# A change to a kernel

A Trainium2 kernel in raw Bass. Each change is traced through the code before it is run; then its result is given, and at the end why.

## The inputs

From the reference program:

~~~python
D_MODEL = 1024
BATCH = 1
SEQ = 256
DEPTH = 1
HEAD_DIM = 64
D_MIX = D_MODEL
GDN_HEADS = (D_MIX // 2) // HEAD_DIM
GDN_WIDTH = GDN_HEADS * HEAD_DIM
SWA_Q_HEADS = (D_MIX - GDN_WIDTH) // HEAD_DIM
SWA_KV_HEADS = 2
SWA_GROUP = SWA_Q_HEADS // SWA_KV_HEADS
SWA_WIDTH = SWA_Q_HEADS * HEAD_DIM
SWA_KV_WIDTH = SWA_KV_HEADS * HEAD_DIM
WINDOW = 128
CONV_WIDTH = 4
CHUNK = 64
D_FF = ((8 * D_MODEL // 3 + 255) // 256) * 256
PROJ_WIDTH = 4 * GDN_WIDTH + 2 * GDN_HEADS + SWA_WIDTH + 2 * SWA_KV_WIDTH
EPS = 1e-6
DEPTH_2 = 2
N_MIXERS = 2
N_HEADS = 16
HEAD_DIM_2 = D_MODEL // N_HEADS
CONV_WIDTH_2 = 3
BRANCHES = ((128, 1), (512, 4), (2048, 16))
NUM_BUCKETS = 32
MAX_DISTANCE = 2048
D_FF_2 = ((8 * D_MODEL // 3 + 255) // 256) * 256
NEG_INF = -1e30
_drawn_inputs = setup_inputs
def setup_inputs(seed=0):
    out = dict(first_inputs(seed))
    for name, value in second_inputs(seed + 1).items():
        if name != "x":
            out[name + "_2"] = value
    return out
def setup_inputs(seed=0):
    import zlib
    import numpy as np
    out = dict(_drawn_inputs(seed))
    spreads = {}
    factors = {'q_norm_w': 3.393, 'k_norm_w': 3.835, 'rel_bias_2': 3.025, 'sinks': 6.881}
    for name, (base, spread) in spreads.items():
        noise = np.random.default_rng([zlib.crc32(name.encode()), seed]).standard_normal(out[name].shape)
        drawn = base * np.exp(spread * noise) if base else spread * noise
        out[name] = __import__('jax').numpy.asarray(drawn.astype(out[name].dtype))
    for name, factor in factors.items():
        out[name] = (out[name] * factor).astype(out[name].dtype)
    return out
~~~

## The kernel

This version passes the check below. Parts that the changes do not touch are left out, as marked.

~~~python
from contextlib import ExitStack
import numpy as np
import concourse.bass as bass
from concourse import mybir
F32, F32R = mybir.dt.float32, mybir.dt.float32r
ALU, ACT, AX = mybir.AluOpType, mybir.ActivationFunctionType, mybir.AxisListType
P = 128
T = 256
TT = T // P
HALF = P // 2
D = 1024
KD = D // P
FF = 2816
JF = FF // 256
HD = 64
EPS = 1e-6
BIG = 1e30
# ... lines 18 to 24 stand in the diff
EARLY_BLOCKS = 1
W_IN, W_OUT = 0, 11
FFN_BASE = [15, 64, 113]
CONV_BASE, CONV_OUT = 48, 60
QKV_BASE, ATT_OUT = 97, 109
N_WEIGHTS = 146
MOD_START = (0, 8, 16, 20, 24)
# ... lines 32 to 38 stand in the diff
STREAM_ORDER += list(zip([r for r in range(N_WEIGHTS + MOD_TOTAL) if r not in {q for q, _, _ in STREAM_ORDER}],
                         ["mod"] * MOD_TOTAL, range(MOD_TOTAL)))
STREAM_ORDER.sort()
GATES_LAST = {6: 8, 7: 9, 8: 10, 9: 6, 10: 7}
ROW_OF = {(kind, n): r for r, kind, n in STREAM_ORDER}
LOADS = [(kind, n, ROW_OF[kind, GATES_LAST.get(n, n) if kind == "w" else n])
         for _, kind, n in STREAM_ORDER if kind == "w" or n >= MOD_START[1]]
LOAD_AT = {(kind, n): i for i, (kind, n, _) in enumerate(LOADS)}
# ... lines 47 to 50 left out
def gate_block(f, j):
    return FFN_BASE[f] + max(3 * j - 1, 0)
def down_block(f, j):
    return FFN_BASE[f] + 3 * j + (4 if j < JF - 1 else 2)
def steps_of_pe():
    at, n = {}, 0
    for w in range(FFN_BASE[0]):
        n += 1
        at[w] = n
    for f, (mixer, count) in enumerate(((CONV_BASE, 16), (QKV_BASE, 16), (N_WEIGHTS, 0))):
        for j in range(JF):
# ... lines 62 to 64 left out
            at[gate_block(f, j)] = at[gate_block(f, j) + 1] = n
# ... lines 66 to 69 left out
        at[down_block(f, JF - 1)] = n
# ... lines 71 to 75 left out
BY_FEATURES = ((0, 0), (0, 1), (1, 0), (1, 1))
BY_TOKENS = ((0, 0), (1, 0), (0, 1), (1, 1))
ROWED = (0, 1, 2, 4)
def slots():
    at = {w: w % 3 for w in range(FFN_BASE[0])}
    for f, mixer in enumerate((CONV_BASE, QKV_BASE, N_WEIGHTS)):
        for j in range(JF):
            at[gate_block(f, j)] = 3 * (j % 2)
            at[gate_block(f, j) + 1] = 3 * (j % 2) + 1
            at[down_block(f, j)] = 2 if j < JF - 1 else 3
# ... lines 86 to 94 left out
    out, at = {}, 0
# ... lines 96 to 105 left out
BIG_INDEX = {n: i for i, (n, _) in enumerate(BIG_LIST)}
BIG_BANKS = [0, 1, 2] * 2 + [0, 1] + [3, 2, 0, 1] * 3 + [3, 2, 0] + [1, 0, 2, 1]
def big_reads(upto, engine):
    return sum(e == engine for _, e in BIG_LIST[:upto + 1])
class Semaphores:
    def __init__(self, new):
# ... lines 112 to 131 left out
        self.mod_ready = new("mod_ready")
        self.dve_step = new("dve_step")
# ... lines 134 to 152 left out
        self.x_ready = new("x_ready")
# ... lines 154 to 157 left out
        self.rstd_ready = new("rstd_ready")
        self.t_ready = new("t_ready")
# ... lines 160 to 209 left out
        self.o_copied = new("o_copied")
# ... lines 211 to 250 left out
def build(nc, stream, x_in, consts_in, vectors_in, gab_in, t5_onehot, t5_log, rel_bias, out):
    t5_scratch = nc.dram_tensor("t5_scratch", (16, 384), F32, kind="Internal")
    with ExitStack() as ctx:
# ... lines 254 to 265 left out
        zero_r = sb("zero_r", [P, 512], F32R)
# ... lines 267 to 272 left out
        a2 = sb("a2", [P, 8])
# ... lines 274 to 294 left out
        with ExitStack() as one:
# ... lines 296 to 303 left out
            inv_b = p1("inv_b", [P, 4 * 4 * P])
# ... lines 305 to 318 left out
            os_ = p1("out_stat", [P, 3, TT * 8])
            rb = p1("rel_bias_sb", [32, 16])
            c_columns = p1("c_columns", [P, 8, 32])
        sc1 = nt[:, 0:6, :].rearrange("p a b -> p (a b)").rearrange("p (h c) -> p h c", h=4)
        eg = pT1[:, :, :].rearrange("p a b -> p (a b)")[:, 0:512].rearrange("p (a b) -> p a b", a=4)
        flat = lambda b: b.rearrange("p a b -> p (a b)")
# ... lines 325 to 331 stand in the diff
        t5r = XT[0:16, 1, 0:384]
        DT = X
        kT, qT, kbT = kqb[:, 0:4, :], kqb[:, 4:8, :], kqb[:, 8:12, :]
        head_sq = [X[:, w, :] for w in range(4)] + [qkT[:, w, :] for w in range(3)]
        vT = inv_p[:, 0:1024].rearrange("p (a b) -> p a b", a=4)
        pad = inv_p[:, 1024:1024 + 2 * 259].rearrange("p (a b) -> p a b", a=2)
        cacc = XT[:, 0, :]
        u0, vn, r1 = inv_b[:, 0:512], inv_b[:, 512:1024], inv_b[:, 1024:1536]
        S1 = inv_b[:, 1536:1792]
# ... lines 341 to 343 left out
        sc_other = inv_b[:, 320:1856].rearrange("p (h c) -> p h c", h=4)
        soft_other = inv_b[:, 1856:1904].rearrange("p (a b) -> p a b", a=6)
# ... lines 346 to 370 left out
        B = [ctx.enter_context(nc.psum_tensor(f"bank{i}", [P, 512], F32)) for i in range(4, 8)]
# ... lines 372 to 425 left out
        def _(sp):
            def load(i):
                if i >= RING:
                    kind, n, _ = LOADS[i - RING]
# ... lines 430 to 460 left out
        def _(pool):
            pool.memset(c_columns[:, :, :], 0.0).then_inc(s.pool_zeroed, 1)
            pool.memset(zero_r[:, :].bitcast(F32), 0.0).then_inc(s.pool_zeroed, 1)
# ... lines 464 to 502 left out
            pool.wait_ge(s.x_ready, 8)
# ... lines 504 to 509 left out
        def _(act):
# ... lines 511 to 521 left out
            def hi(w):
                r = weight_load(w)
                act.wait_ge(raw_landed[r % RING], (r // RING + 1) * 16)
                if FORMER[w] is not None:
                    act.wait_ge(s.block_used, STEP[FORMER[w]])
                act.activation(high_of(w), raw_of(r), ACT.Copy).then_inc(s.hi_ready, 1)
            def squares(n):
                link(act.activation(root_tmp[:, :], ones, ACT.Sqrt))
                for m in range(KD):
                    if n:
                        act.wait_ge(s.x_ready, 8 * (n - 1) + m + 1)
# ... lines 533 to 538 stand in the diff
                if n in (2, 4):
                    act.wait_ge(s.rstd_ready, ROWED.index(n) + 1)
                    act.activation(rrow[:, :], B[3][:, 256:512], ACT.Copy).then_inc(s.row_copied, 1)
            def h_high(n, ks=range(KD)):
                for k in ks:
                    act.wait_ge(s.t_ready, 8 * n + k + 1)
# ... lines 545 to 565 left out
            hi(1)
# ... lines 567 to 580 left out
            for w in range(6):
                hi(w + 2)
# ... lines 583 to 608 left out
            hi(8)
# ... lines 610 to 613 left out
            hi(9)
# ... lines 615 to 617 left out
            hi(10)
# ... lines 619 to 630 left out
            hi(11)
# ... lines 632 to 671 left out
            for gi in range(4):
                act.wait_ge(s.xtr_ready, gi + 1)
                act.activation(X[:, gi, :].rearrange("p (i lo hi) -> p i lo hi", lo=4, hi=32),
                               big(f"tr{gi}")[:, :].rearrange("p (i hi lo) -> p i lo hi", lo=4, hi=32), ACT.Copy).then_inc(s.x_copied, 1)
            for l in range(1, NEXP):
# ... lines 677 to 683 left out
                if l == 3:
                    exps(1, sc_other, range(2))
                    hi(12)
# ... lines 687 to 699 left out
            hi(13)
# ... lines 701 to 707 left out
            for par in range(2):
                rows = slice(64 * par, 64 * par + 64)
                act.activation(oT[rows, :, 0:P], B[2 + par][rows, :].rearrange("p (a b) -> p a b", a=4), ACT.Copy).then_inc(s.o_copied, 1)
# ... lines 711 to 713 left out
            for par in range(2):
                rows = slice(64 * par, 64 * par + 64)
                act.activation(oT[rows, :, P:T], B[par][rows, :].rearrange("p (a b) -> p a b", a=4), ACT.Copy).then_inc(s.o_copied, 1)
            act.wait_ge(s.o_copied, 4)
            act.activation(osq, oT, ACT.Square).then_inc(s.o_squared, 1)
            act.wait_ge(s.o_inv, 1)
            act.activation(os_[:, 2, :], os_[:, 1, :], ACT.Sqrt).then_inc(s.o_rms, 1)
            for i in range(2):
                act.wait_ge(s.o_gated, i + 1)
# ... lines 723 to 729 stand in the diff
                    act.wait_ge(s.hid_ready, TT * (JF * f + j - 1) + t + 1)
                act.activation(sg[:, T * t:T * t + T], B[t][:, 0:256], ACT.Silu,
                               scale=rms[:, t:t + 1] if f else 1.0).then_inc(s.silu_ready, 1)
            def hid_high(f, j):
                act.wait_ge(s.ht_ready, JF * f + j + 1)
                act.activation(hid_parts(j)[0].rearrange("p a b -> p (a b)"), B[2][:, :], ACT.Copy).then_inc(s.hid_hi_ready, 1)
# ... lines 736 to 744 left out
            def turn(n):
                link(act.activation(root_tmp[:, :], ones, ACT.Sqrt))
                for k in range(KD):
                    act.wait_ge(s.x_turned, 4 * (n - 2) + k // 2 + 1)
                    act.activation(normed(n)[0][:, k, :], turned(n, k), ACT.Identity, scale=norm_scale[n][:, k:k + 1]).then_inc(s.h_hi_ready, 1)
                    if k == 3:
                        for i in range(3):
                            square_piece(n, i, *BY_FEATURES[i])
                square_piece(n, 3, *BY_FEATURES[3])
                root(n)
            def ffn(f, following):
# ... lines 756 to 758 left out
                    squares(1)
                    root(1)
                    h_high(1)
                for j in range(JF):
                    if j:
# ... lines 764 to 777 stand in the diff
                    silu(f, j, 1)
                    if f != 1 and j in (8, 9):
                        spread(f, j - 8)
                    if j == JF - 1 and following:
                        hi(following + 1)
                    if j:
                        hid_high(f, j)
                if following:
                    hi(following + 2)
            ffn(0, CONV_BASE)
            turn(2)
            for i in range(4):
                w = CONV_BASE + 3 * i
                if i == 0:
                    hi(w + 3)
                hi(w + 4)
                hi(w + 5)
                hi(w + 6)
                act.wait_ge(s.by_ready, i + 1)
                act.activation(o_hi[:, 2 * i:2 * i + 2, :], yb, ACT.Copy).then_inc(s.by_hi, 1)
            hi(FFN_BASE[1])
            hi(FFN_BASE[1] + 1)
# ... lines 800 to 802 left out
            for i in range(5):
                w, a = QKV_BASE + 3 * i, i + 1
                if i == 0:
                    hi(w + 3)
                if i < 4:
                    hi(w + 4)
                if i:
                    exps(a, sc2)
                if i < 4:
                    hi(w + 5)
                    hi(w + 6)
# ... lines 814 to 819 left out
            hi(FFN_BASE[2])
            hi(FFN_BASE[2] + 1)
# ... lines 822 to 834 left out
        def _(dve):
# ... lines 836 to 840 left out
            def lo(w):
                dve.wait_ge(s.hi_ready, w)
                dve.tensor_tensor(low_of(w), raw_of(weight_load(w)), high_of(w), ALU.subtract).then_inc(s.lo_ready, 1)
            def accumulate(m):
                r = mod_load(m)
                part = max(i for i in range(4) if MOD_START[i] <= m)
                k = m - MOD_START[part]
                mod_acc = mod_accs[part]
                dve.wait_ge(raw_landed[r % RING], 16 * (r // RING + 1))
                if k:
                    dve.wait_ge(s.mod_accumulated, m - MOD_START[1])
                if part < 2:
                    new = mod_acc_first if k < FIRST_BLOCKS else mod_acc
                    old = mod_acc_first if k <= FIRST_BLOCKS else mod_acc
                    if k == 0:
                        dve.tensor_scalar(new, raw[:, r % RING, :], c_act[:, 0:1], None, ALU.mult).then_inc(s.mod_accumulated, 1)
                    else:
                        dve.scalar_tensor_tensor(out=new, in0=raw[:, r % RING, :], scalar=c_act[:, k:k + 1],
                                                 in1=old, op0=ALU.mult, op1=ALU.add).then_inc(s.mod_accumulated, 1)
                    return
                lower, upper = raw[:, r % RING, 0:BLOCK // 2], raw[:, r % RING, BLOCK // 2:]
                if k == 0:
                    link(dve.tensor_scalar(mod_acc, lower, c_act[:, 0:1], None, ALU.mult))
                else:
                    link(dve.scalar_tensor_tensor(out=mod_acc, in0=lower, scalar=c_act[:, 2 * k:2 * k + 1],
                                                  in1=mod_acc, op0=ALU.mult, op1=ALU.add))
                dve.scalar_tensor_tensor(out=mod_acc, in0=upper, scalar=c_act[:, 2 * k + 1:2 * k + 2],
                                         in1=mod_acc, op0=ALU.mult, op1=ALU.add).then_inc(s.mod_accumulated, 1)
            def modulation(part):
                dve.wait_ge(s.mod_summed, part)
                m0 = MOD_COLS[part] // P
                n = (16, 16, 8, 8)[part]
                b0 = V_AT["b_ada"][0] + m0
                ins = dve.tensor_tensor(mods[:, m0:m0 + n], mod_bank[part][:, 480:480 + n], vec[:, b0:b0 + n], ALU.add)
                if part % 2 == 0:
                    link(ins)
                    ins = dve.scalar_tensor_tensor(out=a2[:, :], in0=mods[:, 32:40], scalar=1.0, in1=vecs("norm2"),
                                                   op0=ALU.add, op1=ALU.mult)
                ins.then_inc(s.mod_ready, 1)
# ... lines 880 to 889 left out
            def first_scales(half):
                c, at = slice(4 * half, 4 * half + 4), 480 + 8 * half
                dve.wait_ge(s.rows_summed, 2 * half + 1)
                link(dve.tensor_tensor(a1[:, c], STAT[:, at:at + 4], b_scale[:, c], ALU.add))
                dve.tensor_tensor(a1[:, c], a1[:, c], vecs("norm1")[:, c], ALU.mult).then_inc(s.mod_ready, 1)
            def first_shifts(half):
                c, at = slice(4 * half, 4 * half + 4), 484 + 8 * half
                dve.wait_ge(s.rows_summed, 2 * half + 2)
                dve.tensor_tensor(mods[:, c], STAT[:, at:at + 4], vecs("b_ada")[:, c], ALU.add).then_inc(s.mod_ready, 1)
# ... lines 899 to 904 stand in the diff
                                             in1=rstd, op0=ALU.mult, op1=ALU.mult).then_inc(s.t_ready, 1)
                def low(k):
                    dve.wait_ge(s.h_hi_ready, 8 + k + 1)
                    dve.scalar_tensor_tensor(out=normed(1)[1][:, k, :], in0=nt[:, k, :], scalar=shift2[:, k:k + 1],
                                             in1=normed(1)[0][:, k, :], op0=ALU.add, op1=ALU.subtract).then_inc(s.h_lo_ready, 1)
                for k in range(KD):
                    scaled(k)
                    if k >= 1:
                        low(k - 1)
                low(KD - 1)
            def residual(last):
                for m in range(KD):
                    if m < KD - 2:
# ... lines 918 to 923 stand in the diff
            dve.wait_ge(s.c_act, 2)
            link(dve.tensor_scalar(qk_w[:, :], vecs("qn_w"), HD ** -0.5, None, ALU.mult))
            link(dve.tensor_copy(sink2[:, :, 0], vecs("sinks")))
            link(dve.tensor_copy(sink2[:, :, 1], vecs("sinks")))
            link(dve.tensor_scalar(b_scale[:, :], vecs("b_ada")[:, 8:16], 1.0, None, ALU.add))
            inverse_mean(0)
# ... lines 930 to 948 left out
            lo(1)
# ... lines 950 to 958 left out
            for w in range(6):
# ... lines 960 to 964 left out
                lo(w + 2)
# ... lines 966 to 1020 left out
            lo(8)
            at = MOD_START[1]
            accumulate(at)
# ... lines 1024 to 1027 left out
            lo(9)
# ... lines 1029 to 1038 left out
            accumulate(at)
            at += 1
            lo(10)
            accumulate(at)
# ... lines 1043 to 1061 left out
                wait_big(f"G{gi}")
                big_read(f"G{gi}", dve.tensor_tensor(four(DT[:, gi, :]), four(big(f"G{gi}")[:, :]),
                                                     Gcol.unsqueeze(2).broadcast_to([P, 4, P]), ALU.subtract))
                wait_read(f"G{gi}")
                dve.tensor_tensor(four(DT[:, gi, :]), four(DT[:, gi, :]), future.unsqueeze(1).broadcast_to([P, 4, P]),
                                  ALU.add).then_inc(s.d_shifted, 1)
# ... lines 1068 to 1073 stand in the diff
                big_read(f"kk{gi}", dve.tensor_tensor(AT[:, gi, :], big(f"kk{gi}")[:, :], DT[:, gi, :], ALU.mult))
            dve.wait_ge(s.head_sums, 2)
            link(dve.tensor_scalar(ss[:, 0, :], STAT[:, 96:116], 1.0 / HD, EPS, ALU.mult, ALU.add))
            dve.reciprocal(ss[:, 1, :], ss[:, 0, :]).then_inc(s.head_inv, 1)
            for gi in range(4):
                wait_big(f"qk{gi}")
# ... lines 1080 to 1092 left out
            for _ in range(EARLY_BLOCKS):
                accumulate(at)
                at += 1
            lo(W_OUT)
# ... lines 1097 to 1136 left out
            for l in range(1, NEXP):
# ... lines 1138 to 1155 left out
                if l == 4:
                    softmax_div(0, sc1)
                    lo(W_OUT + 1)
                if l == 5:
                    softmax_inverse(1)
                    softmax_div(1, sc_other)
# ... lines 1162 to 1169 stand in the diff
                dve.tensor_tensor(corner, corner, B[2 + p][0:HALF, :].rearrange("p (q c) -> p q c", c=HALF),
                                  ALU.subtract).then_inc(s.xt_ready, 1)
            accumulate(at)
            at += 1
            pv_low(1, A[0], h_lo[:, 6:8, :], h_hi[:, 6:8, :])
# ... lines 1175 to 1180 stand in the diff
                dve.tensor_tensor(v4(r1, par), v4(vb[:, 1, :], par), B[par][:, 0:256].rearrange("p (i e) -> p i e", e=HD),
                                  ALU.subtract).then_inc(s.r_done, 1)
            for _ in range(OUTPUT_BLOCKS):
                accumulate(at)
                at += 1
            dve.wait_ge(s.o_sums, 1)
# ... lines 1187 to 1192 left out
                dve.wait_ge(s.gates_ready, 1)
                dve.tensor_tensor(o, o, zT[:, 2 * i:2 * i + 2, :], ALU.mult).then_inc(s.o_gated, 1)
            for i in range(2):
                dve.wait_ge(s.o_hi_done, i + 1)
                dve.tensor_tensor(h_lo[:, 2 * i:2 * i + 2, :], oT[:, 2 * i:2 * i + 2, :], h_hi[:, 2 * i:2 * i + 2, :],
                                  ALU.subtract).then_inc(s.o_lo_done, 1)
# ... lines 1199 to 1210 stand in the diff
                    dve.wait_ge(s.acc_tile_done, 3 * r + i + 1)
                else:
                    dve.wait_ge(s.block_used, STEP[last])
                piece = xt[:, t, 512 * c:512 * c + 512]
                bank = acc_of[r][2 * c + t]
                if r == 1:
# ... lines 1217 to 1223 left out
            def turn(n, last):
# ... lines 1225 to 1229 left out
                for i in range(3):
                    add_piece(n - 1, i, *BY_FEATURES[i], last)
                for k in range(4):
                    low(k)
                add_piece(n - 1, 3, *BY_FEATURES[3], last)
# ... lines 1235 to 1240 left out
            def product(f, j, t):
                dve.wait_ge(s.silu_ready, TT * (JF * f + j) + t + 1)
                if f + j:
                    dve.wait_ge(s.ht_ready, JF * f + j)
# ... lines 1245 to 1250 left out
            def hid_low(f, j):
                high, low = hid_parts(j)
                dve.wait_ge(s.hid_hi_ready, JF * f + j + 1)
                dve.tensor_tensor(low.rearrange("p a b -> p (a b)"), B[2][:, :], high.rearrange("p a b -> p (a b)"),
                                  ALU.subtract).then_inc(s.hid_lo_ready, 1)
            def ffn(f, following):
                if f:
# ... lines 1258 to 1263 stand in the diff
                        lo(down_block(f, j - 1))
                    if f == 0 and j in (2, 3, 4, 5):
                        accumulate(MOD_START[3] + j - 2)
                    lo(gate_block(f, j + 1) if j < JF - 1 else down_block(f, j))
                    product(f, j, 0)
                    if j == 1:
                        hid_low(f, 0)
                    if j < JF - 1:
                        lo(gate_block(f, j + 1) + 1)
                    elif following:
                        lo(following)
                    product(f, j, 1)
                    if f == 0 and j == 7:
                        modulation(3)
                    if j:
                        hid_low(f, j)
                if following:
                    lo(following + 1)
# ... lines 1282 to 1284 left out
            for i in range(4):
                w = CONV_BASE + 3 * i
                if i == 0:
                    lo(w + 2)
                    lo(w + 3)
                    dve.wait_ge(s.row_copied, 1)
                    link(dve.tensor_tensor(rrow2[:, :], rrow[:, :], rrow[:, :], ALU.mult))
                lo(w + 4)
                dve.wait_ge(s.block_used, STEP[w + 1])
                link(dve.tensor_tensor(two(c_sb), two(conv_banks[i % 2][1]), both(rrow2[:, :]), ALU.mult))
                lo(w + 5)
# ... lines 1296 to 1311 left out
                lo(w + 6)
                dve.wait_ge(s.by_hi, i + 1)
                dve.tensor_tensor(o_lo[:, 2 * i:2 * i + 2, :], yb, o_hi[:, 2 * i:2 * i + 2, :], ALU.subtract).then_inc(s.by_lo, 1)
            lo(FFN_BASE[1])
            lo(FFN_BASE[1] + 1)
# ... lines 1317 to 1321 left out
            for i in range(5):
# ... lines 1323 to 1325 left out
                if i < 4:
                    if i == 0:
                        lo(w + 2)
                        lo(w + 3)
                        dve.wait_ge(s.row_copied, 2)
                        link(dve.tensor_scalar(back(rrow2[:, :], TT), rrow[:, :].rearrange("p (n c) -> p n c", n=TT), HD ** -0.5, None, ALU.mult))
                    lo(w + 4)
# ... lines 1333 to 1336 left out
                    lo(w + 5)
# ... lines 1338 to 1340 left out
                if i < 4:
                    dve.wait_ge(s.block_used, STEP[w + 1])
                    dve.tensor_tensor(k2[:, i % 2, :, :], two(A[1]), both(rrow[:, :]), ALU.mult).then_inc(s.qk_scaled, 1)
                    lo(w + 6)
                if i:
                    pv_low(a, A[3] if i < 4 else Bs[0], o_lo[:, 2 * i - 2:2 * i, :], o_hi[:, 2 * i - 2:2 * i, :])
            lo(FFN_BASE[2])
            lo(FFN_BASE[2] + 1)
# ... lines 1349 to 1372 left out
        def _(pe):
            def mm(o, l, r, start, stop):
                return pe.matmul(o, l, r, start=start, stop=stop, skip_group_check=True)
            def by_halves(o, l, r, start, stop):
                for par in range(2):
                    half = slice(HALF * par, HALF * par + HALF)
                    ins = mm(o[half, :], l[:, half], r, start, stop)
                return ins
            def three(o, wh, wl, xh, xl, first, last):
                mm(o, wh, xh, first, False)
                mm(o, wh, xl, False, False)
                return mm(o, wl, xh, False, last)
            def column_half(w, bank, ks, after_one=None):
# ... lines 1386 to 1389 left out
                for k in ks:
# ... lines 1391 to 1394 left out
                    elif w == 0 and k == 6:
# ... lines 1396 to 1435 left out
            def token_rows(w, oh_, ol_, k0, banks, order=BY_FEATURES, first=False, r=None, halfway=None, before_last=None):
                pe.wait_ge(s.lo_ready, w + 1)
                for i, (c, t) in enumerate(order):
# ... lines 1439 to 1444 left out
                    for k in range(2):
                        oh, ol = oh_[:, k0 + k, tok], ol_[:, k0 + k, tok]
                        wh, wl = row_pieces((w_hi, w_hi2), w, k, c), row_pieces((w_lo, w_lo2), w, k, c)
                        mm(bank, oh, wh, first and k == 0, False)
                        mm(bank, oh, wl, False, False)
                        ins = mm(bank, ol, wh, False, False)
# ... lines 1451 to 1469 left out
            def rstd(n):
                pe.wait_ge(s.rms_ready, n + 1)
                for t in range(TT):
                    ins = mm(B[3][:, 256 + P * t:256 + P * t + P], rms[:, t:t + 1].broadcast_to([P, P]), ident, True, True)
                ins.then_inc(s.rstd_ready, 1)
            two = lambda b: b[:, :].rearrange("p (a b) -> p a b", a=2)
            def ada(half, i):
# ... lines 1477 to 1479 left out
                for k in range(4):
                    ins = mm(B[i // 2][32 * k:32 * k + 32, :], c_columns[:, 4 * (i % 2) + k, :],
                             ada_raw[i][:, 512 * k:512 * k + 512], i % 2 == 0, i % 2 == 1)
                ins.then_inc(s.ada_used, 1)
            def row_sums(half, u):
                pe.wait_ge(s.rows_copied, 2 * half + u + 1)
                if half + u:
                    pe.wait_ge(s.mod_ready, 2 * half + u)
                for j in range(4):
                    at = 480 + 8 * half + 4 * u + j
                    ins = mm(STAT[:, at:at + 1], mod_rows[half][u][:, P * j:P * j + P], ones, True, True)
                ins.then_inc(s.rows_summed, 1)
            def warm(n):
                for _ in range(n):
                    mm(A[3], zero_r[:, 0:P], zero_r[:, :], True, True)
# ... lines 1495 to 1515 left out
            def modulation(part, columns=range(16)):
                pe.wait_ge(s.mod_accumulated, MOD_START[part + 1] - MOD_START[1])
                for j in columns:
                    ins = by_halves(mod_bank[part][:, 480 + j:481 + j], mod_accs[part][:, P * j:P * j + P], ones, True, True)
                if columns[-1] == (15, 15, 7, 7)[part]:
                    ins.then_inc(s.mod_summed, 1)
# ... lines 1522 to 1527 left out
            def wait_bank(w):
# ... lines 1529 to 1531 left out
                elif v >= 6:
# ... lines 1533 to 1539 left out
            for w in range(6):
                project(w)
                if w == 0:
# ... lines 1543 to 1548 left out
                    mm(B[1][0:16, 0:384], rb[:, :], oh, True, True).then_inc(s.t5_psum, 1)
# ... lines 1550 to 1554 left out
                if w == 4:
                    pe.wait_ge(s.masks_loaded, 16)
                    pe.wait_ge(s.gate_done, 1)
                    for t in range(TT):
                        mm(STAT[:, 32 + 8 * t:40 + 8 * t], tri, g[:, 8 * t:8 * t + 8], True, True)
                    mm(STAT[:, 48:56], ones.broadcast_to([P, P]), g[:, 0:8], True, True).then_inc(s.cum_ready, 1)
# ... lines 1561 to 1574 left out
            def rows(name, coef, tiles, rhs=ident, tts=range(TT), width=T):
                before(name)
                for i, tile in enumerate(tiles):
                    for n, t in enumerate(tts):
                        for par in range(2):
                            col = coef(2 * tile + par, t)
                            ins = mm(big(name)[64 * par:64 * par + 64, width * i + P * n:width * i + P * n + P],
# ... lines 1582 to 1588 left out
            def decay(gi):
                before(f"G{gi}")
                for i in range(4):
                    col = 8 * (gi // 2) + 2 * i + gi % 2
                    ins = mm(big(f"G{gi}")[:, P * i:P * i + P], g[:, col:col + 1].broadcast_to([P, P]), tri, True, True)
                filled(f"G{gi}", ins)
            def products(kind, m, t):
                for gi in (2 * t, 2 * t + 1):
                    before(f"{kind}{gi}")
                for i in range(4):
                    for par in range(2):
                        gi, r = 2 * t + par, slice(64 * par, 64 * par + 64)
                        ins = mm(big(f"{kind}{gi}")[:, P * i:P * i + P], kT[r, i, P * t:P * t + P], m[r, i, P * t:P * t + P], True, True)
# ... lines 1602 to 1657 left out
            def scores(a, bank, q, k):
                for b in range(2):
                    for hh in (2 * b, 2 * b + 1):
                        if a == 1:
                            pe.wait_ge(s.scores_biased, hh + 1)
                        elif a > 0:
                            pe.wait_ge(s.ptrans_copied, 4 * a - 4 + hh + 1)
                    for own in (True, False):
                        for hh in (2 * b, 2 * b + 1):
                            r = slice(64 * (hh % 2), 64 * (hh % 2) + 64)
                            if own:
                                mm(bank[hh][:, 0:256], q(b)[r, P:T], k(b)[r, 0:T], True, True)
                            else:
                                mm(bank[hh][:, 256:384], q(b)[r, 0:P], k(b)[r, 0:P], True, True).then_inc(s.scores_ready, 1)
            def transposes(a, bank, sc, perm):
                for hh in range(4):
# ... lines 1674 to 1678 left out
                    elif a == 1 and hh == 0:
# ... lines 1680 to 1683 left out
            def values(a, bank, pT, v, out=None):
# ... lines 1685 to 1687 left out
                elif a == 2:
                    pe.wait_ge(s.v_scaled, TT)
                for hh in range(4):
                    pe.wait_ge(s.ptrans_copied, 4 * a + hh + 1)
                    o = out[64 * (hh % 2):64 * (hh % 2) + 64, 256 * (hh // 2):256 * (hh // 2) + 256]
                    mm(o[:, 0:P], v(0, hh), pT[:, hh, 256:384], True, True)
                    mm(o[:, P:T], v(0, hh), pT[:, hh, 0:P], True, False)
                    ins = mm(o[:, P:T], v(1, hh), pT[:, hh, P:2 * P], False, True)
# ... lines 1696 to 1703 left out
            def chosen_rows(p):
                for par in range(2):
                    src = XT[:, 2 * p:2 * p + 2, :].rearrange("p g (i two c) -> p (g i) two c", two=2, c=P)[:, :, par, :]
                    ins = mm(B[2 + p][HALF * par:HALF * par + HALF, :].rearrange("p (q c) -> p q c", c=P),
                             second_ident[:, :], src, True, True)
                ins.then_inc(s.xc_ready, 1)
            def compact(l, p):
# ... lines 1711 to 1713 left out
                for q in range(4):
                    for par in range(2):
                        i = 2 * (q % 2) + par
                        ins = mm(B[2 + p][HALF * par:HALF * par + HALF, P * q:P * q + P],
                                 halves(X_of[l][:, 2 * p + q // 2, P * i:P * i + P], l)[1], ident, True, True)
                ins.then_inc(s.xc_ready, 1)
            def below(l, p):
                pe.wait_ge(s.below_ready, 2 * (l - 1) + p + 1)
                for q in range(4):
                    for par in range(2):
                        gi, i = 2 * p + q // 2, 2 * (q % 2) + par
                        at = HALF * (4 * (q // 2) + i)
                        ins = mm(B[p][HALF * par:HALF * par + HALF, HALF * q:HALF * q + HALF],
                                 below_cols[:, p, at:at + HALF], halves(X_of[l][:, gi, P * i:P * i + P], l)[0], True, True)
                ins.then_inc(s.p_ready, 1)
            def change(l, p):
                pe.wait_ge(s.xc_copied, 2 * (l - 1) + p + 1)
                pe.wait_ge(s.p_copied, 2 * (l - 1) + p + 1)
                for q in range(4):
                    for par in range(2):
                        r = slice(HALF * par, HALF * par + HALF)
                        o = B[2 + p][:, HALF * q:HALF * q + HALF] if par else B[p][:, 256 + HALF * q:256 + HALF * q + HALF]
                        ins = mm(o, XC[r, p, P * q:P * q + P], Pm[r, p, HALF * q:HALF * q + HALF], True, True)
                ins.then_inc(s.qt_ready, 1)
            def last_below(p):
                pe.wait_ge(s.x_updated, 4 * (NEXP - 2) + 2 * p + 2)
                pe.wait_ge(s.x_moved, 2 * MOVES.index(NEXP - 1) + p + 1)
                for q in range(8):
                    gi, i = 2 * p + q // 4, q % 4
                    ins = mm(B[p][HALF:P, HALF * q:HALF * q + HALF], AT[0:HALF, gi, P * i + HALF:P * i + P],
# ... lines 1744 to 1749 left out
            def last_change(p):
                pe.wait_ge(s.xf_copied, 3 + p)
                for q in range(8):
                    gi, i = 2 * p + q // 4, q % 4
                    ins = mm(B[2 + p][0:HALF, HALF * q:HALF * q + HALF], Pm6[p][:, HALF * q:HALF * q + HALF],
# ... lines 1755 to 1758 left out
            for l in range(1, NEXP):
                for p in range(2):
                    if l > 1:
                        compact(l, p)
                    elif p:
# ... lines 1764 to 1796 left out
            row_block(W_OUT, h_hi, h_lo, 4, first=True, tiles=range(0, 3))
            pe.wait_ge(s.u_copied, 1)
            for h in range(8):
                r = slice(64 * (h % 2), 64 * (h % 2) + 64)
                e = slice(HD * h, HD * h + HD)
                ins = mm(B[1][r, HD * (h // 2):HD * (h // 2) + HD], kd[:, e], u0[:, e], True, True)
            ins.then_inc(s.s_ready, 1)
            pe.wait_ge(s.xt_ready, 4 + 2)
            for h in range(8):
                r = slice(64 * (h % 2), 64 * (h % 2) + 64)
                ins = mm(B[2 + h % 2][r, P * (h // 2):P * (h // 2) + P], u0[:, HD * h:HD * h + HD], qk_of(h, 0), True, True)
            ins.then_inc(s.o0_ready, 1)
            pe.wait_ge(s.s_copied, 1)
            for i in range(4):
                for par in range(2):
                    r = slice(64 * par, 64 * par + 64)
                    ins = mm(B[par][:, HD * i:HD * i + HD], kbgT[r, i, :], S1[r, HD * i:HD * i + HD], True, True)
            ins.then_inc(s.r_ready, 1)
            row_block(W_OUT, h_hi, h_lo, 4, first=True, tiles=range(3, 6))
# ... lines 1816 to 1820 left out
            row_block(W_OUT, h_hi, h_lo, 4, first=True, tiles=range(6, 8))
            pe.wait_ge(s.vn_copied, 1)
            for h in range(8):
                r = slice(64 * (h % 2), 64 * (h % 2) + 64)
                i = h // 2
                mm(B[h % 2][r, P * i:P * i + P], vn[:, HD * h:HD * h + HD], qk_of(h, 1), h < 2, False)
            for h in range(8):
                r = slice(64 * (h % 2), 64 * (h % 2) + 64)
                i = h // 2
                ins = mm(B[h % 2][r, P * i:P * i + P], S1[r, HD * i:HD * i + HD], qdT[r, i, :], False, True)
            ins.then_inc(s.o1_ready, 1)
            row_block(W_OUT + 1, h_hi, h_lo, 6, tiles=range(0, 4))
# ... lines 1833 to 1837 left out
            row_block(W_OUT + 1, h_hi, h_lo, 6, tiles=range(4, 6))
            pe.wait_ge(s.o_rms, 1)
            for j in range(2):
                for i in range(2):
                    for par in range(2):
                        for t in range(TT):
                            h = 2 * (2 * j + i) + par
                            ins = mm(B[j][64 * par:64 * par + 64, T * i + P * t:T * i + P * t + P],
# ... lines 1846 to 1857 stand in the diff
                wh, wl = pair_of((w_hi, w_hi2), w), pair_of((w_lo, w_lo2), w)
                high, low = normed(n)
                if t == 0:
                    pe.wait_ge(s.lo_ready, w + 2)
                if f + j:
                    pe.wait_ge(s.hid_ready, TT * (JF * f + j - 1) + t + 1)
                tok, bank = slice(P * t, P * t + P), two(B[t])
                for k in range(KD):
# ... lines 1866 to 1869 left out
                    mm(bank, high[:, k, tok], wh[:, k, :, :], k == 0, False)
                    mm(bank, high[:, k, tok], wl[:, k, :, :], False, False)
                    ins = mm(bank, low[:, k, tok], wh[:, k, :, :], False, k == KD - 1)
                ins.then_inc(s.block_used, 1)
            def turn_hid(f, j):
                pe.wait_ge(s.hid_ready, TT * (JF * f + j) + TT)
                if f + j:
                    pe.wait_ge(s.hid_lo_ready, JF * f + j)
                for i in range(2):
# ... lines 1879 to 1886 stand in the diff
            def spread(f, half):
                if f == 0:
                    pe.wait_ge(s.mod_ready, 7)
                if half:
                    pe.wait_ge(s.bc_copied, f + 1)
                v = gate2 if f == 0 else vecs("final")
                for i in range(4):
                    at = 4 * half + i
                    ins = mm(B[3][:, P * i:P * i + P], v[:, at:at + 1].broadcast_to([P, P]), ident, True, True)
                ins.then_inc(s.bc_ready, 1)
# ... lines 1897 to 1908 stand in the diff
                    if j == 1:
                        turn_hid(f, 0)
                    if f == 0 and j == 7:
                        modulation(3, range(8))
                    if f != 1 and j in (8, 9):
                        spread(f, j - 8)
# ... lines 1915 to 1917 left out
                    pe.wait_ge(s.hid_lo_ready, JF * f + j)
                    token_rows(down_block(f, j - 1), *hid_parts(j - 1), 0, A, first=j == 1, halfway=lambda: turn_hid(f, j))
                pe.wait_ge(s.hid_lo_ready, JF * f + JF)
                token_rows(down_block(f, JF - 1), *hid_parts(JF - 1), 0, A, order=BY_FEATURES if f < 2 else BY_TOKENS, r=2 * f + 1,
# ... lines 1922 to 2004 left out
def lay_out(v):
# ... lines 2006 to 2018 left out
    def swiglu(wg, wu, wd):
        out = []
        for j in range(JF + 1):
            if j < JF:
# ... lines 2023 to 2036 left out
    for _, kind, n in STREAM_ORDER:
# ... lines 2038 to 2041 left out
        k, at = n - MOD_START[part], MOD_COLS[part]
# ... lines 2043 to 2083 left out
~~~

## The check

Each version is built for the chip and then run in the instruction-level simulator with its race detector on. The run must end, and the outputs must be finite and agree with the reference within bounds. A version can fail by a data race, a semaphore race, a deadlock, NaN or inf, wrong values, a read of memory that it has not written, or a refusal by the build. The simulator fills memory that was never written with NaN and refuses most reads of bytes that still belong to an earlier tile.

## Change 1, to the kernel above

~~~diff
--- before.py
+++ after.py
@@ -18,7 +18,6 @@
 BLOCK = 2048
 RING = 3
 OUTPUT_BLOCKS = 4
-WARM_NORM1 = 6
 H_SHIFT, H_ROOM = (32, 0, 32, 0, 32, 0), 96
 NEXP = 6
 MOVES = (2, 4, 5)
@@ -32,7 +31,7 @@
 MOD_COLS = (0, 2048, 4096, 5120)
 MOD_TOTAL = MOD_START[-1]
 LOOP_W = 14
-MOD_AT = ((0, 8), (9, 1), (10, 1), (W_OUT, 1 + EARLY_BLOCKS), (W_OUT + 2, 3), (LOOP_W, 6 - EARLY_BLOCKS)) + tuple((FFN_BASE[0] + 3 * j + 2, 1) for j in (2, 3, 4, 5))
+MOD_AT = ((0, 8), (9, 1), (10, 1), (W_OUT, 2 + EARLY_BLOCKS), (W_OUT + 2, 2), (LOOP_W, 6 - EARLY_BLOCKS)) + tuple((FFN_BASE[0] + 3 * j + 2, 1) for j in (2, 3, 4, 5))
 def raw_index(w):
     return w + sum(n for at, n in MOD_AT if at <= w)
 STREAM_ORDER = [(raw_index(w), "w", w) for w in range(N_WEIGHTS)]
@@ -325,7 +324,7 @@
         mod_rows = [[inv_b[:, 1024 * i + 512 * u:1024 * i + 512 * u + 512] for u in range(2)] for i in range(2)]
         ada_raw = [flat(AT), flat(qkT), flat(X), flat(kqb[:, 0:8, :])]
         mod_accs = [None, flat(kqb[:, 0:8, :]), flat(kqb[:, 8:12, :]), None]
-        mod_acc_first, FIRST_BLOCKS = inv_b[:, :], 3
+        mod_acc_first, FIRST_BLOCKS = inv_b[:, :], 4
         gabT, swa_vT = pT1[0:16, 3, 0:T], pT1[:, 3, 0:T]
         oh = XT[0:32, 2, 0:384]
         t5l = XT[0:16, 3, 0:384]
@@ -533,6 +532,8 @@
                     elif m % 4 == 0:
                         act.wait_ge(s.x_upper_loaded if m else s.x_lower_loaded, 16)
                     act.activation(nt[:, m, :], x[:, m, :], ACT.Square).then_inc(s.squared, 1)
+                    if n and m == KD - 3:
+                        hi(FFN_BASE[0] + 1)
             def root(n):
                 act.wait_ge(s.inv_ready, n + 1)
                 act.activation(rms[:, :], inv[:, :], ACT.Sqrt).then_inc(s.rms_ready, 1)
@@ -723,7 +724,6 @@
                 act.activation(h_hi[:, 2 * i:2 * i + 2, :], oT[:, 2 * i:2 * i + 2, :], ACT.Copy).then_inc(s.o_hi_done, 1)
             hi(14)
             hi(15)
-            hi(16)
             def silu(f, j, t):
                 act.wait_ge(s.block_used, STEP[f, j, t])
                 if f + j:
@@ -764,14 +764,16 @@
                         hi(down_block(f, j - 1))
                     hi(gate_block(f, j + 1) if j < JF - 1 else down_block(f, j))
                     if f + j == 0:
+                        hi(gate_block(0, 1) + 1)
+                    silu(f, j, 0)
+                    if j == 1:
+                        hid_high(f, 0)
+                    if f + j == 0:
                         act.wait_ge(s.h_lo_ready, 8 * 2)
                         for i, (c, t) in enumerate(BY_FEATURES):
                             act.wait_ge(s.xt_psum, i + 1)
                             act.activation(xt[:, t, 512 * c:512 * c + 512], A[2 * c + t], ACT.Copy).then_inc(s.xt_copied, 1)
-                    silu(f, j, 0)
-                    if j == 1:
-                        hid_high(f, 0)
-                    if j < JF - 1:
+                    elif j < JF - 1:
                         hi(gate_block(f, j + 1) + 1)
                     elif following:
                         hi(following)
@@ -899,6 +901,7 @@
                 dve.wait_ge(s.mod_ready, 2 * half + 2)
             def h_parts_2():
                 dve.wait_ge(s.rstd_ready, 2)
+                dve.wait_ge(s.mod_ready, 6)
                 rstd = B[3][:, 256:512]
                 def scaled(k):
                     dve.scalar_tensor_tensor(out=nt[:, k, :], in0=x[:, k, :], scalar=a2[:, k:k + 1],
@@ -918,6 +921,8 @@
                         dve.wait_ge(s.acc_tile_done, m // 2 + 1)
                     else:
                         dve.wait_ge(s.block_used, last + 1)
+                    if m == 0:
+                        dve.wait_ge(s.mod_ready, 5)
                     dve.scalar_tensor_tensor(out=x[:, m, :], in0=acc[:, 256 * m:256 * m + 256], scalar=gate1[:, m:m + 1], in1=x[:, m, :],
                                              op0=ALU.mult, op1=ALU.add).then_inc(s.x_ready, 1)
             dve.wait_ge(s.vectors_loaded, 16)
@@ -1068,6 +1073,8 @@
             for gi in range(3):
                 decay(gi)
             decay(3)
+            accumulate(at)
+            at += 1
             for gi in range(4):
                 wait_big(f"kk{gi}")
                 dve.wait_ge(s.d_normed, gi + 1)
@@ -1162,8 +1169,6 @@
                     accumulate(at)
                     at += 1
                     pv_low(0, A[0], h_lo[:, 4:6, :], h_hi[:, 4:6, :])
-            accumulate(at)
-            at += 1
             for p in range(2):
                 dve.wait_ge(s.qt_ready, 2 * (NEXP - 1) + p + 1)
                 corner = X[0:HALF, 2 * p:2 * p + 2, :].rearrange("p g (i c) -> p (g i) c", c=P)[:, :, HALF:P]
@@ -1175,6 +1180,8 @@
             lo(W_OUT + 2)
             dve.wait_ge(s.s_ready, 1)
             dve.tensor_copy(S1, B[1][:, 0:256]).then_inc(s.s_copied, 1)
+            accumulate(at)
+            at += 1
             dve.wait_ge(s.r_ready, 1)
             v4 = lambda ap, par: ap.rearrange("p (i two e) -> p i two e", two=2, e=HD)[:, :, par, :]
             for par in range(2):
@@ -1199,12 +1206,10 @@
             while at < MOD_START[3]:
                 accumulate(at)
                 at += 1
+            modulation(1)
             lo(14)
-            modulation(1)
-            modulation(2)
             lo(15)
             residual(14)
-            lo(16)
             both = lambda row: row.unsqueeze(1).broadcast_to([P, 2, T])
             def add_piece(r, i, c, t, last):
                 if i < 3:
@@ -1258,6 +1263,8 @@
                     dve.wait_ge(s.rms_ready, 2 * f + 2)
                 else:
                     inverse_mean(1)
+                    modulation(2)
+                    lo(FFN_BASE[0] + 1)
                     h_parts_2()
                 for j in range(JF):
                     if j:
@@ -1846,12 +1853,10 @@
                                      os_[:, 2, 8 * t + h:8 * t + h + 1].broadcast_to([P, HD]), ident, True, True)
                 ins.then_inc(s.o_rows, 1)
             row_block(W_OUT + 1, h_hi, h_lo, 6, tiles=range(6, 8))
+            modulation(1)
             pe.wait_ge(s.o_lo_done, 1)
             row_block(W_OUT + 2, h_hi, h_lo, 0)
-            pe.wait_ge(s.o_copied, 2)
-            modulation(1)
             pe.wait_ge(s.o_lo_done, 2)
-            modulation(2, range(8))
             row_block(W_OUT + 3, h_hi, h_lo, 2, n=1)
             def gate_up(f, j, t, after_two=None):
                 w, n = gate_block(f, j), 2 * f + 1
@@ -1879,8 +1884,9 @@
                     for t in range(TT):
                         ins = pe.transpose(B[2][:, T * i + P * t:T * i + P * t + P], hid[:, T * t + P * i:T * t + P * i + P], ident)
                 ins.then_inc(s.ht_ready, 1)
-            def x_by_tokens():
-                for c, t in BY_FEATURES:
+            def x_by_tokens(pieces):
+                pe.wait_ge(s.x_ready, 8)
+                for c, t in pieces:
                     for i in range(4):
                         ins = pe.transpose(A[2 * c + t][:, P * i:P * i + P], x[:, 4 * c + i, P * t:P * t + P], ident)
                     ins.then_inc(s.xt_psum, 1)
@@ -1897,12 +1903,11 @@
             def ffn(f):
                 if f == 0:
                     sums(1, 2)
+                    modulation(2, range(8))
+                    x_by_tokens(BY_FEATURES[0:1])
                     rstd(1)
-                    for _ in range(WARM_NORM1):
-                        mm(B[0][:, :], zero_r[:, 0:P], zero_r[:, :], True, True)
+                    x_by_tokens(BY_FEATURES[1:])
                 gate_up(f, 0, 0, (lambda: turn(2 * f + 1, 1)) if f else None)
-                if f == 0:
-                    x_by_tokens()
                 gate_up(f, 0, 1)
                 for j in range(1, JF):
                     gate_up(f, j, 0)
~~~

### Trace

1. Hunks in the diff's order.
- `WARM_NORM1` goes.
- `MOD_AT`: one block moves from before weight 13 to before weight 11.
- `FIRST_BLOCKS` 3 to 4: buffers `inv_b`, `kqb[:, 0:8]`.
- ACT: `hi(16)` leaves the tail and joins `squares(1)` after m = 5. `hi(18)` moves before `silu(0,0,0)`, and the `xt` copies move after it.
- DVE waits: `mod_ready` 6 in `h_parts_2`, 5 in `residual`.
- DVE `accumulate`: one added before the `kk` loop, one removed before the corner loop, one added after the `S1` copy.
- DVE: `modulation(1)` precedes `lo(14)`. `modulation(2)` and `lo(16)` follow `inverse_mean(1)`.
- PE: `modulation(1)` runs before `o_lo_done` 1, and the `o_copied` wait goes. `modulation(2)` runs after `sums(1, 2)`.
- PE: `x_by_tokens` is split around `rstd(1)`, with a wait on `x_ready` 8. The warm matmuls on B[0] go.

2. Does DVE order match the stream? `raw_index` now gives w8, m8, w9, m9, w10, m10, m11, m12, w11, w12, m13, m14, w13, m15 to m19, w14, w15, w16. DVE does `lo(10)`, accumulate 10, the new 11 before `kk`, 12 by `EARLY_BLOCKS = 1`, then `lo(11)`. `lo(12)` at l == 4 is followed by the loop's 13, then 14, then `lo(13)`. The new call after `S1` takes 15 and `OUTPUT_BLOCKS` takes 16 to 19, so `while at < MOD_START[3]` finds at = 20 and does nothing. The orders agree.

3. Can the three-slot ring stall? Each load reuses the slot of the item three places earlier. w11 needs m10, w12 needs m11, m13 needs m12, m14 needs w11. w13 needs w12; m15 needs m13; m17 needs w13. w14, w15 and w16 need m17, m18 and m19. w17 needs w14, w18 needs w15, w19 needs w16. `hi(11)` needs only m10, which directly follows `lo(10)`. `hi(12)` at l == 3 needs m11, done before `kk`. No item depends on a later one.

4. Is the accumulator handover right? Part 1 is m = 8 to 15. For k = 0 to 3 `new` is `inv_b`. At k = 4 (m = 12) `old` is `inv_b`, since 4 <= 4, and `new` is `kqb[:, 0:8]`. That write sits where m = 11 made it before, before `lo(W_OUT)`. m = 11 now updates `inv_b` in place, within the interval in which `inv_b` already had to survive to the same handover. m = 15 writes only `kqb[:, 0:8]`, already the accumulator. m = 16 first writes `kqb[:, 8:12]` after the `r_done` work, as before. Each later read waits on `m - MOD_START[1]`, so the read-after-write is held by a semaphore.

5. Do `mod_ready` values name the right writes? First scales and shifts give 4. `modulation(1)` gives 5 and writes `mods[16:32]`, and `gate1` in `residual` waits for 5. `modulation(2)` gives 6, on the `a2` write, and `h_parts_2` waits for 6. `modulation(3)` gives 7, which `spread` awaits. DVE issues them in that order.

6. Does losing `pe.wait_ge(s.o_copied, 2)` open a bank? `modulation(1)` writes columns 480 to 495 of `mod_bank[1]`, whose definition is left out. PE has already passed `pe.wait_ge(s.o_rms, 1)`. ACT emits `o_rms` after `act.wait_ge(s.o_copied, 4)`, through the squares, sums and inverse. The copies out of B[0] to B[3] are therefore finished. A conflict with the DVE reads of `o_rows` in B[0] or B[1] would need `mod_bank[1]` to be one of those. The removed value 2 is the two copies out of B[2] and B[3], which points to one of those two banks. The mapping itself is not printed.

7. Does the moved `modulation(1)` deadlock? PE waits `mod_accumulated` 8, which is m = 15, done before `o_sums`. DVE waits `mod_summed` 1 before `lo(14)`; PE reaches it without weight 14 or `o_lo_done`. Closed.

8. Can `modulation(2)` on PE and DVE deadlock? DVE signals `inv_ready` in `inverse_mean(1)`, then waits `mod_summed` 2. PE emits that right after `sums(1, 2)`, before `rstd(1)`. `squares(1)` contains `hi(16)`, which needs m19 and the earlier user of its slot, both earlier work. `lo(16)` is after `lo(15)`; `gate_up(0,0,0)` waits `lo_ready` 17, then met. No cycle.

9. Is `kqb[:, 8:12]` intact for the later PE `modulation(2)`? Its last writer is m = 19, and PE waits `mod_accumulated` 12. `hi(17)` and the rest of ACT's FFN follow `h_high(1)`, whose `t_ready` comes after DVE's `modulation(2)` and hence after PE's read. Only `squares` into `nt` and `hi(16)` are earlier, and `hi(16)` was earlier still before.

10. Does DVE's read of `mod_bank[2]` meet a PE write? After `inv_ready`, ACT may finish `root(1)` and PE may run `rstd(1)` on `B[3][:, 256:512]` while DVE reads columns 480 to 487. If `mod_bank[2]` were B[3], nothing would order them. It would also be a conflict if the sums read by `inverse_mean` shared that bank with PE's `modulation(2)`. The definitions of `mod_bank` and `sums` are left out. The Trainium skill's PSUM page makes different banks safe. With B[0], B[1] or B[2], the next FFN writer follows `h_lo_ready`, after this read. The printed lines show no overlap, so this stays a risk.

11. Does early `x_by_tokens` overwrite something? It writes A[0], then the other three A banks. `residual` reads `acc` 256 columns at a time, eight pieces, each with `x_ready`. `pe.wait_ge(s.x_ready, 8)` covers all reads of A and all writes of `x`.

12. Does the later `xt` copy reach everyone? ACT still waits `h_lo_ready` 16 and `xt_psum` before each copy. The copies precede `silu(0,0,1)`, whose product gives `hid_ready` 2. PE's `turn_hid(0,0)` waits that before `token_rows(..., first=j == 1)` rewrites A. The A banks are free by then.

13. Is `hi` order kept? 14, 15, 16, 17, 18, then down block 19; the `elif` prevents a second `hi(18)` at f + j = 0. Slots() gives 17 and 18 slots 3 and 4, which weights 0 to 14 (`w % 3`) do not use. `hi(18)` now runs before `silu`; any aliasing of its buffer is in left-out lines. Its raw slot needs `lo(15)` only.

14. The warm matmuls had no reader. `gate_up(0,0,0)` starts B[0] afresh at k = 0. Closed.

15. The counts, stream order and handovers agree, and no printed access is left unordered. The riskiest access is DVE's read of `mod_bank[2]` beside `rstd(1)`, closed only if that bank is not B[3]. `pe.wait_ge(s.x_ready, 8)` closes the largest new PSUM write. The forecast is a pass, with a bank race as the main alternative.

Verdict before the run: it passes the check (chance of passing: 70 in 100).

### Result

The version passed the check.

## Why change 1 passed

A near version failed with a data race:

~~~text
RaceCondition: Single-core race (core 0)
READ(a2) without proper synchronization with prior op WRITE(a2) which is DVE instruction #267, but this READ is only synchronized with DVE instructions through #266.
Prior Instruction I-2278 : DVE TensorScalarPtr wait:S[dve_step]>=93 out=[dt.float32@a2_set:[[8, 128], [1, 8]]] in=[dt.float32@mods_set+32:[[48, 128], [1, 8]], 1, dt.float32@vec_set+16:[[211, 128], [1, 8]]] op0=AluOpType.add reverse0=False op1=AluOpType.mult reverse1=False apply_transpose=False is_tensor_scalar_addr=False is_scalar_tensor_tensor=True is_tensor_tensor_scan=False negate_second_output=False  update:S[mod_ready]++1
[cut]
~~~

From that version to this one (the hunks that bear on the fault; 7 others are left out):

~~~diff
--- before.py
+++ after.py
@@ -902,4 +902,5 @@
             def h_parts_2():
                 dve.wait_ge(s.rstd_ready, 2)
+                dve.wait_ge(s.mod_ready, 6)
                 rstd = B[3][:, 256:512]
                 def scaled(k):
@@ -1263,4 +1265,5 @@
                     inverse_mean(1)
                     modulation(2)
+                    lo(FFN_BASE[0] + 1)
                     h_parts_2()
                 for j in range(JF):
~~~

The easiest place to break is `a2`. `modulation(2)` now runs just before `h_parts_2`, whose `scaled` takes `a2[:, k:k + 1]` as a scalar operand. The write ends in `ins.then_inc(s.mod_ready, 1)`, the sixth increment, and the new `dve.wait_ge(s.mod_ready, 6)` holds the read until it lands.

The near version had the same move without that wait. Its message names the write of `a2`, DVE instruction #267 with `S[mod_ready]++1`, and a read synchronized only through #266. The reading instruction is cut off, but `scaled` is the likely one. Its wait `rstd_ready` 2 comes from a chain that starts at `inverse_mean(1)`, issued before `modulation(2)`, so it says nothing of the later write.

In the earlier passing kernel `modulation(2)` stood before `residual(14)`. The later DVE increments that led through `x_ready` to `rstd_ready` likely covered it.

The rule comes from the message and from the Trainium skill's VectorE page: program order does not make a same-engine read-after-write safe, and a scalar operand can be read stale. The page also says one intervening DVE op removed the stale read; `lo(FFN_BASE[0] + 1)` now intervenes, but this wait alone names the `a2` write. The near version's behaviour on a chip was not run.

The trace in hindsight. The forecast was right. Step 5 holds the deciding fact: `modulation(2)` gives 6 "on the `a2` write, and `h_parts_2` waits for 6". It did not say that `rstd_ready` no longer covers that write after the move, and step 15 ranked a bank overlap as the riskiest access instead. The ring order, the 12 accumulated blocks and the `lo_ready` 17 recount correctly. One sentence is too strong: step 9 says that only `squares` and `hi(16)` come before `h_high(1)`, but `root(1)`, which writes `rms`, stands there too; the printed lines show no write of `kqb` in it, so the step's conclusion holds. Steps 6 and 10 rested on the left-out `mod_bank` definition, and step 13 on a left-out buffer. The pass settles those doubts for the simulator only.

To carry over. When a producer is moved to just before its consumer on VectorE, check that an explicit drain stands between them or that the consumer waits, directly or through a chain, on a semaphore raised by that write or by a later VectorE compute instruction; a wait whose chain starts before the producer does not cover it.
